# A change to a kernel

A Trainium2 kernel in Tile. Each change is traced through the code before it is run; then its result is given, and at the end why.

## The inputs

From the reference program:

~~~python
D_MODEL = 1024
BATCH = 1
SEQ = 2048
DEPTH = 1
CTX_LEN = 256
GRID_W = 64
N_BRANCH = 4
BR_W = 512
EPS = 1e-6
CONV_W = 4
DT_MIN = 1e-3
DT_MAX = 1e-1
HG_HEADS = 4
HG_DK = BR_W // HG_HEADS
HG_CHUNK = 64
S5_GROUP = 16
S5_GROUPS = BR_W // S5_GROUP
S5_STATE = 64
LRU_BLOCKS = 8
LRU_BW = BR_W // LRU_BLOCKS
LRU_C = 8.0
M2_HEADDIM = 64
M2_HEADS = BR_W // M2_HEADDIM
M2_GROUPS = 2
M2_HPG = M2_HEADS // M2_GROUPS
M2_STATE = 64
M2_CHUNK = 64
M2_XBC = BR_W + 2 * M2_GROUPS * M2_STATE
IN_SIZES = (BR_W,) * 9 + (M2_XBC, 2 * M2_HEADS, BR_W)
IN_SPLITS = tuple(sum(IN_SIZES[:i + 1]) for i in range(len(IN_SIZES) - 1))
IN_COLS = sum(IN_SIZES)
kernel_name = 'hybrid_gated_recurrent_flow_block'
_first_inputs = setup_inputs
_narrow_inputs = setup_inputs
~~~

The reference program's inputs, by name, type and shape:

~~~text
x: float32 [1, 2048, 1024]
c: float32 [1, 1024]
ctx: float32 [1, 256, 1024]
c_ctx: float32 [1024]
norm_w: float32 [1, 1024]
w_mod: float32 [1, 1024, 3072]
b_mod: float32 [1, 3072]
w_in: float32 [1, 1024, 5904]
hg_lb_logits: float32 [2, 2, 512]
hg_norm: float32 [1, 512]
s5_a_re: float32 [1, 2, 32, 64]
s5_a_im: float32 [1, 2, 32, 64]
s5_log_step: float32 [1, 2, 32]
s5_b_re: float32 [1, 32, 64, 16]
s5_b_im: float32 [1, 32, 64, 16]
s5_c_re: float32 [1, 32, 16, 64]
s5_c_im: float32 [1, 32, 16, 64]
s5_d: float32 [1, 512]
s5_w_glu: float32 [1, 512, 512]
s5_b_glu: float32 [1, 512]
lru_conv_w: float32 [1, 4, 512]
lru_conv_b: float32 [1, 512]
lru_gate_w: float32 [1, 2, 2, 8, 64, 64]
lru_gate_b: float32 [1, 2, 2, 8, 64]
lru_lam: float32 [1, 2, 512]
m2_conv_w: float32 [1, 4, 768]
m2_conv_b: float32 [1, 768]
m2_dt_bias: float32 [1, 2, 8]
m2_a_log: float32 [1, 2, 8]
m2_d: float32 [1, 8]
m2_norm: float32 [1, 512]
w_branch: float32 [1, 4, 512, 1024]
w_gate: float32 [1, 4, 1024, 1024]
b_gate: float32 [1, 4, 1024]
w_out: float32 [1, 1024, 1024]
final_norm: float32 [1024]
~~~

## The kernel

This version passes the check below. Parts that the changes do not touch are left out, as marked.

~~~python
from contextlib import ExitStack, contextmanager
import concourse.bass as bass
import concourse.bass_isa as bass_isa
import concourse.tile as tile
from concourse import mybir
from concourse.masks import make_identity
from concourse._compat import with_exitstack
F32 = mybir.dt.float32
F16 = mybir.dt.float16
I32 = mybir.dt.int32
AF = mybir.ActivationFunctionType
ALU = mybir.AluOpType
AX = mybir.AxisListType
PSUM = bass.MemoryType.PSUM
DRAM = bass.MemoryType.DRAM
P = 128
DM = 1024
KD = DM // P
NCTX = 256
NLAT = 2048
T = NCTX + NLAT
BW = 512
NCT = BW // P
CH = 64
EPS = 1e-6
SEG = 512
LSEG = [(NCTX + SEG * i, SEG) for i in range(NLAT // SEG)]
CSEG = (0, NCTX)
NF = 32
PV = {}
# ... lines 31 to 36 left out
NPV = _at
C_Q, C_I, C_FF, C_FB, C_ZA, C_SU, C_SZ, C_LX, C_LZ, C_XBC, C_MZ = 0, 4, 8, 12, 16, 20, 24, 28, 32, 36, 42
@with_exitstack
def hybrid_block(ctx: ExitStack, tc: tile.TileContext, x, ctxx, w_in, w_dt, w_mod, w_gate, w_branch, w_out, w_glu,
                 pv, lru_gw, s5_ld, s5_bc, m2_rows, m2_d, final_norm, out, dbg=None, parts="ABCD"):
    nc = tc.nc
    V, S, G, TE = nc.vector, nc.scalar, nc.gpsimd, nc.tensor
    cst = ctx.enter_context(tc.tile_pool(name="cst", bufs=1))
    wp = ctx.enter_context(tc.tile_pool(name="wp", bufs=2))
    tiny = ctx.enter_context(tc.tile_pool(name="tiny", bufs=3))
    hst = ExitStack()
    hp = hst.enter_context(tc.tile_pool(name="hp", bufs=1, side="right"))
    dr = ctx.enter_context(tc.tile_pool(name="dr", bufs=1, space=DRAM))
    pmm = ctx.enter_context(tc.tile_pool(name="pmm", bufs=2, space=PSUM))
    ident = cst.tile([P, P], F32, name="ident")
    make_identity(nc, ident)
    pvt = cst.tile([P, NPV], F32, name="pvt")
    nc.sync.dma_start(pvt, pv)
    def pcol(name, i=0, n=1):
        a, w = PV[name]
        return pvt[:, a + i:a + i + n]
    def ps(name):
        return pmm.tile([P, SEG], F32, tag="mm", name=name)
    def pow2_scale(mx, extra=None, tag="s"):
        g_ = tag if tag == "z" else ""
        ma = tiny.tile([P, 1], F32, tag="pa" + g_, name="pa")
        G.partition_all_reduce(ma, mx, P, bass_isa.ReduceOp.absmax)
        mb = tiny.tile([P, 1], F32, tag="pb" + g_, name="pb")
        V.tensor_scalar(mb, ma, 2.0 ** -100, None, ALU.max)
        e = tiny.tile([P, 1], I32, tag="pe" + g_, name="pe")
        V.tensor_scalar(e, mb.bitcast(I32), 0x7F800000, None, ALU.bitwise_and)
        sc = tiny.tile([P, 1], I32, tag="psc" + tag, name="psc")
        V.tensor_scalar(sc, e, -1, 268 << 23, ALU.mult, ALU.add)
        un = tiny.tile([P, 1], I32, tag="pun" + tag, name="pun")
        V.tensor_scalar(un, e, 1, -(14 << 23), ALU.mult, ALU.add)
        un = un.bitcast(F32)
        if extra is not None:
            u2 = tiny.tile([P, 1], F32, tag="pu2" + tag, name="pu2", bufs=8)
# ... lines 75 to 78 left out
    def later(n):
        p = tc.cur_priority
        tc.cur_priority = p + n
        yield
        tc.cur_priority = p
    def wload(src, kt, n, extra, dst=None, pool=None, bufs=2, tag=""):
        pool = pool or wp
        raw = pool.tile([P, KD * P], F32, tag="raw", name="raw", bufs=2 if pool is wp else 1)
        rv = raw[:, :kt * n]
        nc.sync.dma_start(rv, src.rearrange("p k c -> p (k c)"))
        if dst is None:
            hi = pool.tile([P, KD * P], F16, tag="whi", name="whi", bufs=bufs)
            lo = pool.tile([P, KD * P], F16, tag="wlo", name="wlo", bufs=bufs)
# ... lines 92 to 95 left out
        mx = tiny.tile([P, 1], F32, tag="mx" + tag, name="mx")
        S.activation(hi, rv, AF.Abs, accum_out=mx)
        sc, un = pow2_scale(mx, extra, tag=tag or "s")
        S.activation(hi, rv, AF.Copy, scale=sc)
        V.scalar_tensor_tensor(lo, rv, sc, hi, ALU.mult, ALU.subtract)
        return hi, lo, un
    def rsqrt(ms, f, root=False):
        n = ms.shape[1]
        def t(nm):
            return tiny.tile([P, n], F32, tag=f"nt{nm}{n}", name="nt" + nm, bufs=2)
# ... lines 106 to 119 left out
    def rounded(o, x, f):
        V.tensor_scalar(o, x, f, None, ALU.mult)
        V.tensor_scalar(o, o, 12582912.0, None, ALU.add)
        V.tensor_scalar(o, o, -12582912.0, None, ALU.add)
    def expx(pool, o, x):
        sh = list(x.shape)
        n, r, p = (pool.tile(sh, F32, tag=f"ex{i}{sh[1]}", name=f"ex{i}", bufs=1) for i in range(3))
# ... lines 127 to 133 left out
        k = pool.tile(sh, I32, tag=f"ex3{sh[1]}", name="ex3", bufs=1)
# ... lines 135 to 139 left out
    def softplus(pool, o, v, sign=1.0):
        sh = list(o.shape)
        def t(nm):
            return pool.tile(sh, F32, tag="sp" + nm, name="sp" + nm, bufs=1)
        av, e, d, z, p = t("a"), t("e"), t("d"), t("z"), t("p")
        V.tensor_scalar(av.bitcast(I32), v.bitcast(I32), 0x7FFFFFFF, None, ALU.bitwise_and)
        V.tensor_scalar(av, av, -1.0, None, ALU.mult)
        expx(pool, e, av)
        V.tensor_scalar(d, e, 2.0, None, ALU.add)
        V.reciprocal(d, d)
        V.tensor_tensor(d, d, e, ALU.mult)
        V.tensor_tensor(z, d, d, ALU.mult)
        V.tensor_scalar(p, z, 1.0 / 17, 1.0 / 15, ALU.mult, ALU.add)
        for m in (13, 11, 9, 7, 5, 3, 1):
            V.tensor_tensor(p, p, z, ALU.mult)
            V.tensor_scalar(p, p, 1.0 / m, None, ALU.add)
        V.tensor_tensor(p, p, d, ALU.mult)
        V.tensor_scalar(av, v, sign, 0.0, ALU.mult, ALU.max)
        V.scalar_tensor_tensor(o, p, 2.0, av, ALU.mult, ALU.add)
    def conv(o, xi, s, w, b):
        n = s[1]
        V.tensor_scalar(o, xi, w(1), b, ALU.mult, ALU.add)
        rl = n if s[0] == 0 else CH
        ov = o.rearrange("p (r c) -> p r c", c=rl)
        xv = xi.rearrange("p (r c) -> p r c", c=rl)
        for k in (0, 2, 3):
            sh = k - 1
            a, e = max(0, -sh), rl - max(0, sh)
            V.scalar_tensor_tensor(ov[:, :, a:e], xv[:, :, a + sh:e + sh], w(k), ov[:, :, a:e], ALU.mult, ALU.add)
    def skew(ap, nj, step):
        return bass.AP(ap.tensor, ap.offset, [[step, nj]] + [list(v) for v in ap.ap])
    tri = []
    for d in range(2):
        t_ = cst.tile([P, P], F32, name=f"tri{d}")
# ... lines 174 to 177 left out
    ones = cst.tile([P, P], F32, name="ones")
    G.memset(ones, 1.0)
    SL = 16
    NK = T // SL
    NKC = NCTX // SL
    NKL = NLAT // SL
    NGR = 32
    def s5_params():
        q_ = {}
        def keep(nm, shape, pool):
            q_[nm] = pool.tile(shape, F32, name="s5" + nm)
            return q_[nm]
# ... lines 190 to 196 left out
        def t32(nm):
            return s5t.tile([P, NGR], F32, name="s5" + nm)
        ld = s5t.tile([P, 3, NGR], F32, name="ld")
# ... lines 200 to 211 left out
        pw = s5t.tile([P, 2, 18, NGR], F32, name="s5pw")
# ... lines 213 to 226 left out
        ni_, odd, up = (s5t.tile([P, NGR], I32, name="s5i" + n_) for n_ in "abc")
# ... lines 228 to 268 left out
        def g16(ap):
            return ap.rearrange("p (g q) -> p g q", q=16)
# ... lines 271 to 297 left out
    if "B" in parts:
        s5d = s5ds.enter_context(tc.tile_pool(name="s5d", bufs=1))
        s5b = s5bs.enter_context(tc.tile_pool(name="s5b", bufs=1))
        s5u = s5bs.enter_context(tc.tile_pool(name="s5u", bufs=1))
        s5t = s5ts.enter_context(tc.tile_pool(name="s5t", bufs=1))
        with later(5000):
            s5q = s5_params()
    sil = cst.tile([P, 16], F32, name="sil")
    S.activation(sil, pvt[:, PV["c"][0]:PV["c"][0] + 16], AF.Silu)
    def silu_c(pool):
        o = pool.tile([P, KD, 32], F32, name="silc", bufs=1)
        V.memset(o, 0.0)
        V.tensor_copy(o[:, :, 0:2], sil.rearrange("p (b k) -> p k b", b=2))
        return o
    modv = cst.tile([P, 16, 2], F32, name="modv")
    hraw = [[hp.tile([P, 2, DM], F32, name=f"h{n_}{i}") for n_ in ("hi", "lo")] for i in range(4)]
    hlat = [[t_.rearrange("p a c -> p (a c)").bitcast(F16).rearrange("p (k t) -> p k t", k=KD) for t_ in h_] for h_ in hraw]
    mixc = ExitStack()
    hcp = mixc.enter_context(tc.tile_pool(name="hcp", bufs=1, side="right"))
    hctx = (hcp.tile([P, KD, NCTX], F16, name="hchi"), hcp.tile([P, KD, NCTX], F16, name="hclo"))
    gtd = dr.tile([DM], F32, name="gtd")
    def hseg(s):
        return hctx if s[0] == 0 else hlat[(s[0] - NCTX) // SEG]
    with tc.tile_pool(name="modp", bufs=1) as mp, tc.tile_pool(name="xp", bufs=1) as xp, \
            tc.tile_pool(name="pxt", bufs=4, space=PSUM) as pxt:
        def ld(nm):
            return mp.tile([P, 2, DM], F32, tag="ld", name=nm, bufs=6)
        def xnorm(s, room=None):
            xts, nb = [], s[1] // P
            src = ctxx if s[0] == 0 else x[s[0] - NCTX:s[0] - NCTX + s[1]]
            ss = tiny.tile([P, 4], F32, tag="ss4", name="ss4")[:, :nb]
            for j in range(nb):
# ... lines 330 to 333 left out
                sq = xp.tile([P, DM], mybir.dt.bfloat16, tag="sq", name="sq", bufs=1)
# ... lines 335 to 340 left out
            dg = xp.tile([P, 4, P], F32, tag="dg", name="dg", bufs=2)
# ... lines 342 to 357 left out
        mrow = mp.tile([P, SEG], F32, name="mrow")
# ... lines 359 to 364 left out
        aff = cst.tile([P, 2, KD, 2], F32, name="aff")
# ... lines 366 to 368 left out
        ab = tiny.tile([P, 2, KD, 2], F32, tag="ab", name="ab", bufs=1)
        V.tensor_scalar(ab.rearrange("p a k b -> p (a k b)").bitcast(I32), afl.bitcast(I32), 0x7FFFFFFF, None, ALU.bitwise_and)
        bd = tiny.tile([P, KD, 2], F32, tag="bd", name="bd", bufs=1)
        V.scalar_tensor_tensor(bd, ab[:, 0], 32.0, ab[:, 1], ALU.mult, ALU.add)
        mx = tiny.tile([P, 1], F32, tag="mx", name="mxh")
        V.tensor_reduce(mx, bd, AX.XY, ALU.max)
        sc, un = pow2_scale(mx, tag="h")
        undo_h = cst.tile([P, 1], F32, name="undo_h")
        V.tensor_copy(undo_h, un)
        affs = cst.tile([P, 2, KD, 2], F32, name="affs")
        V.tensor_scalar(affs.rearrange("p a k b -> p (a k b)"), afl, sc, None, ALU.mult)
        for si, s in enumerate([CSEG] + LSEG):
# ... lines 381 to 389 left out
            for k in range(KD):
                pt = pxt.tile([P, SEG], F32, tag="xt", name="pt")
# ... lines 392 to 397 left out
                hf = xp.tile([P, SEG], F32, tag="hf", name="hf", bufs=3)
# ... lines 399 to 401 left out
        pg = pxt.tile([P, SEG], F32, tag="xt", name="pgt")
# ... lines 403 to 410 left out
        row = xp.tile([P, SEG], F32, tag="hf", name="row", bufs=3)
        S.copy(row, pg)
        sel = mp.tile([P, 2], F32, name="sel")
        V.tensor_tensor(sel, ident[:, 0:64:32], ident[:, 64:128:32], ALU.add)
        for i in range(2):
            pg = pxt.tile([P, SEG], F32, tag="xt", name="pgt")
# ... lines 417 to 419 left out
            grow = xp.tile([1, SEG], F32, tag="hf", name="grow", bufs=3)
            S.copy(grow, pg[0:1, :])
            nc.sync.dma_start(gtd[None, i * SEG:i * SEG + SEG], grow)
    s5ts.close()
    def proj(w, s, out, t0=0, n=None):
        wh, wl, _ = w
        hh, hl = hseg(s)
        n = s[1] if n is None else n
        hh, hl = hh[:, :, t0:t0 + n], hl[:, :, t0:t0 + n]
        for k in range(KD):
            TE.matmul(out, wh[:, k, :], hh[:, k, :], start=(k == 0), stop=False)
            TE.matmul(out, wh[:, k, :], hl[:, k, :], start=False, stop=False)
            TE.matmul(out, wl[:, k, :], hh[:, k, :], start=False, stop=(k == KD - 1))
    yd = [dr.tile([P, NCT, NLAT], F32, name=f"yd{k}") for k in range(4)]
    ysums = cst.tile([P, 32], F32, name="ysums")
    ysum = [ysums[:, a:b] for a, b in ((0, 16), (16, 20), (20, 24), (24, 32))]
    HT, QT = T // 2, T // 4
    def lru(zl):
        with tc.tile_pool(name="lru", bufs=1) as lp, tc.tile_pool(name="lrup", bufs=4, space=PSUM) as pl:
            nsp = lp.tile([P, 8], F32, name="nsp")
            softplus(lp, nsp, pcol("lru_lam", 0, 8), -1.0)
            na = lp.tile([P, 8], F32, name="na")
            V.tensor_scalar(na, nsp, -8.0, None, ALU.mult)
            pa = lp.tile([P, 8], F32, name="pa8")
            V.tensor_scalar(pa, nsp, 8.0, None, ALU.mult)
            hq = [slice(64 * i, 64 * i + 64) for i in range(2)]
            gws = [lp.tile([P, 16, 64], F32, tag=t_, name="gws" + t_, bufs=2) for t_ in "ra"]
            gwh = [lp.tile([P, 16, 64], F16, name=f"gwh{i}") for i in range(2)]
            gwl = lp.tile([P, 16, 64], F16, name="gwl")
            mxw = tiny.tile([P, 2], F32, tag="mxw", name="mxw", bufs=1)
# ... lines 450 to 453 left out
            mx = tiny.tile([P, 1], F32, tag="mx", name="mxw1")
            V.tensor_reduce(mx, mxw, AX.X, ALU.add)
            gsc, un = pow2_scale(mx, tag="w")
            gun = lp.tile([P, 1], F32, name="gun")
# ... lines 458 to 461 left out
            for ct in range(NCT):
                wx = wload(w_in[C_LX + ct], KD, P, undo_h)
                mxs = tiny.tile([P, 5], F32, tag="mxx", name="mxx", bufs=2)
                xc = lp.tile([P, T], F32, tag="xc", name="xc")
                for s in [CSEG] + LSEG:
# ... lines 467 to 469 left out
                    xr = lp.tile([P, SEG], F32, tag="xr", name="xr", bufs=2)
# ... lines 471 to 474 left out
                mx = tiny.tile([P, 1], F32, tag="mx", name="mxx1")
                V.tensor_reduce(mx, mxs, AX.X, ALU.add)
                xsc, xun = pow2_scale(mx, gun, tag="x")
                xhl = [lp.tile([P, T], F16, tag=f"xhl{i}", name=f"xhl{i}") for i in range(2)]
# ... lines 479 to 484 left out
                with tc.manual_schedule(engines={mybir.EngineType.Activation}):
                    for d in (1, 0):
                        r = rs[d] = lp.tile([P, T], F32, tag="r", name="r", bufs=2)
                        i = is_[d] = lp.tile([P, T], F32, tag="i", name="i", bufs=3)
                        for gi, g in ((0, r), (1, i)):
                            for s in [CSEG] + LSEG:
                                n = s[1]
                                pg = pl.tile([P, SEG], F32, tag="pg", name="pg")
# ... lines 493 to 500 left out
                    for d in (1, 0):
                        ci = d * 4 + ct
                        a, r = lp.tile([P, T], F32, tag="a", name="a", bufs=2), rs[d]
# ... lines 504 to 506 left out
                        for h in qv:
                            a2 = lp.tile([P, QT], F32, tag="a2", name="a2")
# ... lines 509 to 527 left out
    def hgrn(zqq, zqz):
        with tc.tile_pool(name="hg", bufs=1) as lp, tc.tile_pool(name="hg2", bufs=1) as l2, tc.tile_pool(name="hgp", bufs=1, space=PSUM) as pl:
            def small(nm):
                return lp.tile([P, 8], F32, name=nm)
# ... lines 532 to 543 left out
            rst = lp.tile([P, NCTX], F32, name="rst")
            V.memset(rst, 1.0)
            V.memset(rst.rearrange("p (c j) -> p c j", j=32)[:, :, 0:1], 0.0)
            atd = dr.tile([2, NLAT // SEG, P, 4, P], F32, name="atd")
            pa = pl.tile([P, 4, P], F32, name="pa")
            V.memset(pa, 0.0)
            for hd in range(NCT):
                wi = wload(w_in[C_I + hd], KD, P, undo_h)
                vts = {}
                for s in [CSEG] + LSEG[::-1]:
# ... lines 554 to 562 left out
                    vts[s] = l2.tile([P, 4, P], F32, tag="vt", name="vt", bufs=6)
                    S.activation(vts[s][:, :nb].rearrange("p a b -> p (a b)"), pv_[:, :s[1]], AF.Copy, scale=wi[2])
                qt = l2.tile([P, NLAT], F32, tag="qt", name="qt")
                nc.sync.dma_start(qt, zqq[hd])
                S.activation(qt, qt, AF.Silu)
                ob = lp.tile([P, NLAT // P, P], F32, tag="ob", name="ob")
                for d in (1, 0):
# ... lines 570 to 572 left out
                    kf = l2.tile([P, T], F32, tag="kf", name="kf", bufs=2)
# ... lines 574 to 580 left out
                    bf = l2.tile([P, T], F32, tag="bf", name="bf", bufs=2)
# ... lines 582 to 587 left out
                    for s in order:
# ... lines 589 to 597 left out
                        d32 = tiny.tile([P, 16], F32, tag="d32", name="d32")[:, :n32]
                        S.activation(d32, be, AF.Exp)
                        d64 = tiny.tile([P, 8], F32, tag="d64", name="d64")[:, :n32 // 2]
                        V.tensor_tensor(d64, d32[:, 0::2], d32[:, 1::2], ALU.mult)
                        dec = tiny.tile([P, 4], F32, tag="dec", name="dec")[:, :nb]
                        V.tensor_tensor(dec, d64[:, 0::2], d64[:, 1::2], ALU.mult)
                        kh = l2.tile([P, SEG], F32, tag="kh", name="kh", bufs=2)[:, :n]
# ... lines 605 to 607 left out
                        if lat:
                            mid = tiny.tile([P, 16], F32, tag="mid", name="mid")
                            V.tensor_scalar(mid, be, 0.5, None, ALU.mult)
                            dd = l2.tile([P, SEG], F32, tag="dd", name="dd", bufs=2)
                            V.tensor_tensor(dd.rearrange("p (c j) -> p c j", j=32), bv, mid[:, :, None].to_broadcast([P, n32, 32]), ALU.subtract)
                            q = qt[:, t0:t0 + n]
                            qa = l2.tile([P, SEG], F32, tag="qa", name="qa", bufs=2)
# ... lines 615 to 640 left out
                        pk = pl.tile([P, SEG], F32, tag="pk", name="pk", bufs=1)
                        for i in range(nb):
                            TE.transpose(pk[:, i * P:(i + 1) * P], kh[:, i * P:(i + 1) * P], ident)
                        kt = lp.tile([P, 4, P], F32, tag="kt", name="kt", bufs=2)
                        S.copy(kt[:, :nb].rearrange("p a b -> p (a b)"), pk[:, :n])
                        if lat:
                            at = lp.tile([P, 4, P], F32, tag="att", name="att", bufs=2)
# ... lines 648 to 650 left out
                            else:
                                ab = lp.tile([P, 4, P], F32, tag="atb", name="atb", bufs=2)
                                nc.sync.dma_start(ab, atd[hd % 2, t0 // SEG])
                                V.tensor_tensor(at, at, ab, ALU.add)
                            po = pl.tile([P, 4, P], F32, tag="po", name="po")
                        pkv = pl.tile([P, 4, P], F32, tag="pkv", name="pkv")
# ... lines 657 to 659 left out
                        for blk in blks:
# ... lines 661 to 664 left out
                            ns = lp.tile([P, P], F32, tag="st", name="st", bufs=6)
# ... lines 666 to 677 left out
                for j in range(4):
                    zt = l2.tile([P, SEG], F32, tag="dd" if j < 2 else "kh", name="zt", bufs=2)
# ... lines 680 to 683 left out
                ms = tiny.tile([P, 16], F32, tag="ms", name="ms")
                for j in range(4):
                    sq = l2.tile([P, 4, P], F32, tag="qa", name="sq", bufs=2)
# ... lines 687 to 689 left out
                for j in range(4):
# ... lines 691 to 693 left out
                    pt = pl.tile([P, SEG], F32, tag="pk", name="pot", bufs=1)
# ... lines 695 to 699 left out
    NB = T // P
    def mamba(zm):
        NG = 2
        RW = BW + P
        rdr = dr.tile([NB, 2, 16, P], F32, name="rdr")
        sdr = dr.tile([NLAT // P, P, 256], F32, name="sdr")
        xbd = dr.tile([NB, P, RW], F32, name="xbd")
        xfd = dr.tile([NCT, P, NLAT], F32, name="xfd")
        def bch(ap, n):
            return ap[:, :, None].to_broadcast([P, ap.shape[1], n])
        with tc.tile_pool(name="mam", bufs=1) as lp:
            bT = lp.tile([P, T], F32, name="bT")
            cT = lp.tile([P, NG, NLAT], F32, name="cT")
            cjx = lp.tile([P, 2, NB, 8, 2], F32, name="cjx")
            ldt = lp.tile([P, NB, 16], F32, name="ldt")
            wxf = lp.tile([P, 2, NB, 8], F32, name="wxf")
            decs = lp.tile([P, 2, NB, 4], F32, name="decs")
            dcol = lp.tile([P, NCT], F32, name="dcol")
            for i in range(2):
                nc.sync.dma_start(dcol[64 * i:64 * i + 64], m2_d[i::2].partition_broadcast(64))
            def state(st, d, b, xb):
                wx = lp.tile([P, 8, 64], F32, tag="wx", name="wx", bufs=2)
                V.tensor_tensor(wx, xb[:, 0:BW].rearrange("p (h e) -> p h e", h=8), bch(wxf[:, d, b], 64), ALU.mult)
                pk = ps("pst")[:, 0:256]
                wv = wx.rearrange("p h e -> p (h e)")
                for g in range(NG):
                    TE.matmul(pk[64 * g:64 * g + 64, :], xb[:, BW + 64 * g:BW + 64 * g + 64], wv[:, 256 * g:256 * g + 256], start=True, stop=True)
                ns = lp.tile([P, 256], F32, tag="mst", name="mst", bufs=3)
                if st is None:
                    V.tensor_copy(ns, pk)
                else:
                    V.tensor_tensor(ns.rearrange("p (h e) -> p h e", h=4), st.rearrange("p (h e) -> p h e", h=4), bch(decs[:, d, b], 64), ALU.mult)
                    V.tensor_tensor(ns, ns, pk, ALU.add)
                return ns
            with tc.tile_pool(name="mam0", bufs=1) as l1, tc.tile_pool(name="mamp0", bufs=2, space=PSUM) as pl:
                wd = wload(w_dt, KD, 16, undo_h)
                pd = pl.tile([P, NB, 16], F32, tag="pd", name="pd", bufs=1)
# ... lines 737 to 745 left out
                rows = l1.tile([P, 32], F32, name="rows")
                nc.sync.dma_start(rows, m2_rows.partition_broadcast(P))
                dtr = l1.tile([P, NB * 16], F32, name="dtr")
                V.scalar_tensor_tensor(dtr.rearrange("p (a b) -> p a b", b=16), pd, wd[2], rows[:, None, 0:16].to_broadcast([P, NB, 16]), ALU.mult, ALU.add)
                dtv = l1.tile([P, NB, 16], F32, name="dtv")
# ... lines 751 to 753 left out
                na = l1.tile([P, 16], F32, name="mna")
                expx(l1, na, rows[:, 16:32])
                da = l1.tile([P, 2, NB, 8], F32, name="mda")
# ... lines 757 to 759 left out
                half = l1.tile([P, P], F32, name="half")
# ... lines 761 to 764 left out
                cums = l1.tile([P, NB, 2, 16], F32, name="cums")
                neg = l1.tile([P, NB, 8], F32, name="neg")
                for d in range(2):
                    past = l1.tile([P, P], F32, tag="past", name="past", bufs=2)
                    V.tensor_tensor(past, ones, tri[d], ALU.subtract)
                    past64 = l1.tile([P, P], F32, tag="past64", name="past64", bufs=2)
                    V.tensor_tensor(past64, past, half, ALU.mult)
                    trih = l1.tile([P, P], F32, tag="trih", name="trih", bufs=2)
# ... lines 773 to 775 left out
                    def sums(m):
                        pc = pl.tile([P, NB * 8], F32, tag="pc", name="pcum", bufs=2)
                        TE.matmul(pc, m, dv, start=True, stop=True)
                        return pc.rearrange("p (b h) -> p b h", h=8)
# ... lines 780 to 794 left out
                for b0 in range(0, NB, 4):
                    nb = min(4, NB - b0)
                    cr = l1.tile([32, 4, P], F32, tag="cr", name="cr", bufs=2)
                    px = pl.tile([P, SEG], F32, tag="pc", name="pcr", bufs=2)
# ... lines 799 to 803 left out
            with tc.tile_pool(name="mam1", bufs=2) as l1, tc.tile_pool(name="mamp1", bufs=2, space=PSUM) as pl:
                ws = []
                for c in range(6):
                    wh = l1.tile([P, KD, P], F16, name=f"mwh{c}", bufs=1)
                    wl = l1.tile([P, KD, P], F16, name=f"mwl{c}", bufs=1)
                    un = l1.tile([P, 1], F32, name=f"mun{c}", bufs=1)
# ... lines 810 to 812 left out
                for s in [CSEG] + LSEG[::-1]:
                    n = s[1]
                    b0, nb = s[0] // P, n // P
                    rows = l1.tile([P, 4, RW], F32, tag="xbr", name="xbr")
                    for c in range(6 if s[0] else 5):
                        pq = ps("pxbc")
                        proj(ws[c], s, pq[:, :n])
                        xr = l1.tile([P, SEG], F32, tag="xr", name="xr")
                        S.activation(xr[:, :n], pq[:, :n], AF.Copy, scale=ws[c][2])
                        xc = l1.tile([P, SEG], F32, tag="xc", name="xc")
                        conv(xc[:, :n], xr[:, :n], s, lambda k: pcol("m2_cw", k * 6 + c), pcol("m2_cb", c))
                        if c < 4:
                            dst = l1.tile([P, SEG], F32, tag="xs", name="xs")[:, :n]
# ... lines 826 to 837 left out
                        if c < 5:
                            pk = pl.tile([P, SEG], F32, tag="pk", name="pxk")
# ... lines 840 to 849 left out
            with tc.tile_pool(name="mam2", bufs=2) as l2, tc.tile_pool(name="mamp2", bufs=1, space=PSUM) as pl:
                def xload(b):
                    xb = l2.tile([P, RW], F32, tag="xb", name="xb", bufs=4)
                    nc.sync.dma_start(xb, xbd[b])
                    return xb
# ... lines 855 to 857 left out
                for b in range(2, NB):
# ... lines 859 to 861 left out
                    if pi == 0:
                        pair = slice(t0, t0 + 2 * P)
                        zt = l2.tile([P, NCT, 2 * P], F32, tag="ztk", name="ztk")
                        nc.sync.dma_start(zt, zm[:, :, pair].rearrange("c p t -> p c t"))
                        xf = l2.tile([P, NCT, 2 * P], F32, tag="xf", name="xf")
                        nc.sync.dma_start(xf, xfd[:, :, pair].rearrange("c p t -> p c t"))
                    xb = xload(b)
                    sg = l2.tile([P, NG, 256], F32, tag="sg", name="sg")
                    pS = [pl.tile([P, P], F32, tag=f"psc{g}", name=f"psc{g}") for g in range(NG)]
                    rc = l2.tile([P, NG, 4, P], F32, tag="rc", name="rc")
                    for g in range(NG):
                        own, other = slice(64 * g, 64 * g + 64), slice(64 - 64 * g, 128 - 64 * g)
                        TE.matmul(pS[g], bT[own, b * P:b * P + P], cT[own, g, t0:t0 + P], start=True, stop=True)
                        nc.sync.dma_start(sg[other, g], sdr[b - 2, own])
                        S.copy(sg[own, g], st[own])
                        for d, q in ((0, own), (1, other)):
                            nc.sync.dma_start(rc[q, g].rearrange("p h i -> p (h i)"),
                                              rdr[b, 1, d * 8 + 4 * g:d * 8 + 4 * g + 4, :].rearrange("h i -> (h i)").partition_broadcast(64))
                    rcf = rc.rearrange("p g h i -> p (g h i)")
                    S.activation(rcf, rcf, AF.Exp)
                    V.tensor_tensor(rc, rc, cT[:, :, None, t0:t0 + P].to_broadcast([P, NG, 4, P]), ALU.mult)
                    xv = xb[:, 0:BW].rearrange("p (h e) -> p h e", h=8)
                    py = [pl.tile([P, 2, P], F32, tag=f"py{g}", name=f"py{g}") for g in range(NG)]
                    ws = []
                    for d in range(2):
                        rb = l2.tile([P, 8, P], F32, tag="rb", name="rb", bufs=4)
                        nc.sync.dma_start(rb.rearrange("p h i -> p (h i)"), rdr[b, 0, d * 8:d * 8 + 8, :].rearrange("h i -> (h i)").partition_broadcast(P))
                        sm = l2.tile([P, NG, P], F32, tag="sm", name="sm", bufs=2)
                        for g in range(NG):
                            V.tensor_tensor(sm[:, g], pS[g], tri[d], ALU.mult)
# ... lines 892 to 900 left out
                    for g in range(NG):
                        for u in range(2):
                            for i in range(2):
                                h = 4 * g + 2 * u + i
                                TE.matmul(py[g][64 * i:64 * i + 64, u, :], xv[:, h, :], ws[0][:, h, :], start=True, stop=False)
                            for i in range(2):
                                h4 = 2 * u + i
                                TE.matmul(py[g][64 * i:64 * i + 64, u, :], sg[:, g, h4 * 64:h4 * 64 + 64], rc[:, g, h4, :], start=False, stop=True)
                    if b != NB - 1:
                        st = state(st, 0, b, xb)
                    for c in range(NCT):
                        V.scalar_tensor_tensor(xf[:, c, ps_], xf[:, c, ps_], dcol[:, c:c + 1], py[c // 2][:, c % 2, :], ALU.mult, ALU.add)
# ... lines 913 to 922 left out
                    ss = tiny.tile([P, 2], F32, tag="mss", name="mss")
                    V.tensor_copy(ss, pm[:, 0:2])
                    r = rsqrt(ss, 1.0 / BW)
                    dg = l2.tile([P, 2, P], F32, tag="mdg", name="mdg", bufs=1)
# ... lines 927 to 934 left out
    def zproj(ws, name, fn=AF.Copy, ahead=99):
        zd = dr.tile([len(ws), P, NLAT], F32, name="zd" + name)
        for c, w in enumerate(ws):
            w = wload(w, KD, P, undo_h, pool=zq, bufs=zbufs, tag="z")
            for s in LSEG:
                t0 = s[0] - NCTX
                pz = zpp.tile([P, SEG], F32, tag="zp", name="zp")
                with later(1 << 20):
                    proj(w, s, pz)
                zo = zq.tile([P, SEG], F32, tag="zo", name="zo", bufs=2)
                if c < ahead:
                    S.activation(zo, pz, fn, scale=w[2])
                else:
                    V.tensor_scalar(zo, pz, w[2], None, ALU.mult)
                nc.sync.dma_start(zd[c, :, t0:t0 + SEG], zo)
        return zd
    gates = {}
    def gproj(keys, name):
        zd = zproj([w_gate[k, do] for k, do in keys], name, ahead=4 * KD - 2)
        for c, key in enumerate(keys):
            gates[key] = zd[c]
    def s5(q_, zs5):
        usd = dr.tile([NGR, SL, 16, NK], F32, name="usd")
        ysd = dr.tile([SL, BW, NKL], F32, name="ysd")
        wsd = dr.tile([NGR // 4, P, 31 * 16 + 16], F32, name="wsd")
        pwc, ccx, btp, a4, pwp, btx = (q_[n_] for n_ in ("pwc", "ccx", "btp", "a4", "pwp", "btx"))
        def uload(lp, g):
            ug = lp.tile([P, 2, NK], F32, tag="ug", name="ug", bufs=3)
            nc.sync.dma_start(ug, usd[g].rearrange("(t j) q k -> (j q) t k", t=2))
            return ug
        def outer(lp, pw_, x3, n, g, nm, into, bufs):
            o = lp.tile([P, 2, n * 16], F32, tag="o" + nm, name="o" + nm, bufs=bufs)
            t_ = lp.tile([P, 2, n * 16], F32, tag="ot", name="ot", bufs=1)
            sh = [P, 2, n, 16]
            a0, a1 = (pw_[:, c, 0:n, g][:, None, :, None].to_broadcast(sh) for c in range(2))
            xg = x3[:, :, g * 16:g * 16 + 16]
            b0, b1 = (xg[:, 1:3], xg[:, 0:2]) if into else (xg[:, 0:2][:, ::-1], xg[:, 1:3][:, ::-1])
            b0, b1 = (b_[:, :, None, :].to_broadcast(sh) for b_ in (b0, b1))
            V.tensor_tensor(o.rearrange("p c (s q) -> p c s q", q=16), a0, b0, ALU.mult)
            V.tensor_tensor(t_.rearrange("p c (s q) -> p c s q", q=16), a1, b1, ALU.mult)
            V.tensor_tensor(o, o, t_, ALU.add)
            return o
        vst = ExitStack()
        vv = vst.enter_context(tc.tile_pool(name="s5v", bufs=1, side="right")).tile([P, NK, 2, NGR], F32, name="vv")
        def chain(h):
            gs = slice(h * 16, h * 16 + 16)
            for k in range(1, NK):
                t_ = s5d.tile([P, 2, 2, 16], F32, tag="sq1", name="sq1", bufs=2)
                V.tensor_tensor(t_, a4[:, :, :, gs], vv[:, k - 1, :, gs][:, None].to_broadcast([P, 2, 2, 16]), ALU.mult)
                V.tensor_tensor(vv[:, k, :, gs], vv[:, k, :, gs], t_[:, :, 0], ALU.add)
                V.tensor_tensor(vv[:, k, :, gs], vv[:, k, :, gs], t_[:, :, 1], ALU.add)
        with tc.tile_pool(name="s5i", bufs=2) as lp, tc.tile_pool(name="s5ip", bufs=1, space=PSUM) as pl:
            for ct in range(NCT):
                w = wload(w_in[C_SU + ct], KD, P, undo_h)
                us = s5u.tile([P, SL, NK], F32, tag="us", name="us")
# ... lines 990 to 997 left out
                for g in range(8 * ct, 8 * ct + 8):
                    ug = uload(lp, g)
                    fb = outer(lp, pwp, btx, 16, g, "fb", True, 2)
                    pf = pl.tile([P, 2, 2, P], F32, tag="pf", name="pf", bufs=2)
# ... lines 1002 to 1004 left out
                    fs = lp.tile([P, 2, 2, P], F32, tag="fs", name="fs", bufs=2)
                    S.copy(fs.rearrange("p a b c -> p (a b c)"), pf.rearrange("p a b c -> p (a b c)"))
                    pv_ = pl.tile([P, 2, NK], F32, tag="pv", name="pv", bufs=2)
# ... lines 1008 to 1016 left out
        with tc.tile_pool(name="s5o", bufs=2) as lp, tc.tile_pool(name="s5op", bufs=1, space=PSUM) as pl:
            chain(1)
            pw_ = pl.tile([P, 31 * 16], F32, name="pwk")
            V.memset(pw_, 0.0)
            for g0 in range(0, NGR, 4):
                cas = [outer(lp, pwc, ccx, 18, g0 + i, f"ca{i}", False, 2) for i in range(4)]
                h64 = g0 // 4 % 2 * 64
                dsel = lp.tile([P, 64], F32, tag="dsel", name="dsel", bufs=1)
# ... lines 1025 to 1034 left out
                wk = lp.tile([P, 31 * 16], F32, tag="wk", name="wk", bufs=1)
                S.copy(wk, pw_)
                nc.sync.dma_start(wsd[g0 // 4, :, 0:496], wk)
                for i in range(4):
# ... lines 1039 to 1041 left out
                    tt = lp.tile([P, 384], F32, tag="tt", name="tt", bufs=3)
                    nc.sync.dma_start(tt, skew(wsd[g0 // 4, 32 * i:32 * i + 16, 0:384], 8, 16))
                    sg = lp.tile([P, 2, NKL], F32, tag="sgs", name="sgs", bufs=2)
                    S.copy(sg[0:64].rearrange("p c k -> p k c"), vv[0:64, NKC - 1:NK - 1, :, g])
                    S.copy(sg[64:128].rearrange("p c k -> p k c"), vv[64:128, NKC - 1:NK - 1, :, g][:, ::-1])
                    py = pl.tile([P, 2, NKL], F32, tag="pys", name="pys", bufs=2)
# ... lines 1048 to 1054 left out
                    yo = lp.tile([P, 2, NKL], F32, tag="yo", name="yo")
# ... lines 1056 to 1060 left out
        with tc.tile_pool(name="s5e", bufs=1) as lp, tc.tile_pool(name="s5ep", bufs=2, space=PSUM) as pl:
            yb = lp.tile([P, NCT, NKL, SL], F32, name="yb")
            wg = []
            for ct in range(NCT):
                d_ = (lp.tile([P, NCT, P], F16, name=f"wgh{ct}"), lp.tile([P, NCT, P], F16, name=f"wgl{ct}"))
                w = wload(w_glu[ct], NCT, P, None, dst=d_)
                u = lp.tile([P, 1], F32, name=f"ug{ct}")
                V.tensor_copy(u, w[2])
                wg.append((w[0], w[1], u))
            for jb in range(4):
                js = slice(jb * 4, jb * 4 + 4)
                yv = lp.tile([P, NCT, 4, NKL], F32, tag="yv", name="yv", bufs=2)
# ... lines 1073 to 1076 left out
                mx = tiny.tile([P, 1], F32, tag="mx", name="mxg")
                V.tensor_reduce(mx, yf, AX.X, ALU.max, apply_absolute_value=True)
                sc, un = pow2_scale(mx, tag="g")
                gh = lp.tile([P, NCT, SEG], F16, tag="gh", name="gh")
                gl = lp.tile([P, NCT, SEG], F16, tag="gl", name="gl")
                S.activation(gh.rearrange("p a b -> p (a b)"), yf, AF.Copy, scale=sc)
                V.scalar_tensor_tensor(gl.rearrange("p a b -> p (a b)"), yf, sc, gh.rearrange("p a b -> p (a b)"), ALU.mult, ALU.subtract)
                for ct in range(NCT):
                    pg = pl.tile([P, SEG], F32, tag="pgl", name="pgl")
# ... lines 1086 to 1089 left out
                    ub = tiny.tile([P, 1], F32, tag="ub", name="ubg", bufs=8)
                    V.tensor_tensor(ub, un, wg[ct][2], ALU.mult)
                    sg = lp.tile([P, SEG], F32, tag="sge", name="sge", bufs=2)
                    S.activation(sg, pg, AF.Sigmoid, bias=pcol("s5_b_glu", ct), scale=ub)
                    V.tensor_tensor(yb[:, ct, :, js].rearrange("p k j -> p j k"), yv[:, ct], sg.rearrange("p (j k) -> p j k", j=4), ALU.mult)
            for ct in range(NCT):
                z = lp.tile([P, NLAT], F32, tag="z5", name="z5", bufs=2)
# ... lines 1097 to 1100 left out
    wod = dr.tile([2, P, KD, DM], F16, name="wod")
    uno = cst.tile([P, 1], F32, name="uno")
    yhd = [dr.tile([2, P, NCT, NLAT], F16, name=f"yhd{k}") for k in range(4)]
    uny = {}
    def split_out(src, scale, hi, lo):
        raw = wp.tile([P, KD * P], F32, tag="raw", name="raws", bufs=2)
        sv = raw if src.ndim == 2 else raw.rearrange("p (a b) -> p a b", b=SEG)
        nc.sync.dma_start(sv, src)
        th = wp.tile([P, KD * P], F16, tag="whi", name="sph", bufs=2)
        tl = wp.tile([P, KD * P], F16, tag="wlo", name="spl", bufs=2)
        S.activation(th, raw, AF.Copy, scale=scale)
        V.scalar_tensor_tensor(tl, raw, scale, th, ALU.mult, ALU.subtract)
        for o, t in ((hi, th), (lo, tl)):
            nc.sync.dma_start(o, t if src.ndim == 2 else t.rearrange("p (a b) -> p a b", b=SEG))
    def ysplit(k):
        mxy = tiny.tile([P, 1], F32, tag="mx", name="mxy")
        V.tensor_reduce(mxy, ysum[k], AX.X, ALU.add)
        sc, un = pow2_scale(mxy, tag="y")
        scy = cst.tile([P, 2], F32, name=f"scy{k}")
# ... lines 1120 to 1127 left out
    def wout_split():
        mxs = cst.tile([P, KD], F32, name="mxs")
        for f in range(KD):
            raw = wp.tile([P, KD * P], F32, tag="raw", name="rawo", bufs=2)
            nc.sync.dma_start(raw, w_out[:, f, :])
            wb_ = wp.tile([P, KD * P], F16, tag="whi", name="wo", bufs=2)
            S.activation(wb_, raw, AF.Abs, accum_out=mxs[:, f:f + 1])
            yield
        mxo = tiny.tile([P, 1], F32, tag="mx", name="mxo")
# ... lines 1137 to 1142 left out
    def step(n):
        for _ in zip(range(n), steps):
            pass
    def beside():
        for k in brs[:-2]:
            yield from ysplit(k)
        yield from wout_split()
        for k in brs[-2:-1]:
            yield from ysplit(k)
    steps = beside()
    zqs = ExitStack()
    zq = zqs.enter_context(tc.tile_pool(name="zq", bufs=2, side="right"))
    zpp = zqs.enter_context(tc.tile_pool(name="zpp", bufs=2, space=PSUM))
    def win(c0):
        return [w_in[c0 + c] for c in range(NCT)]
    zbufs = 2
    brs = [k for k in (1, 2, 3, 0) if "ABCD"[k] in parts]
    early = [(brs[-1], do) for do in range(KD)] + [(k, do) for do in range(KD) for k in brs[:-1]]
    zs5 = zproj(win(C_SZ), "s", AF.Silu) if "B" in parts else None
    zlru = zproj(win(C_LZ), "l", AF.Silu) if "C" in parts else None
    zmam = zproj(win(C_MZ), "m", AF.Silu) if "D" in parts else None
    zhq = zproj(win(C_Q), "q") if "A" in parts else None
    zhz = zproj(win(C_ZA), "z") if "A" in parts else None
    gproj(early[:NF], "g")
    if "B" in parts:
# ... lines 1168 to 1172 left out
    if "A" in parts:
# ... lines 1174 to 1180 left out
    with tc.tile_pool(name="gp", bufs=1) as gp, tc.tile_pool(name="yp", bufs=4) as yp, tc.tile_pool(name="mgp", bufs=1) as mgp, \
            tc.tile_pool(name="pbr", bufs=3, space=PSUM) as pbr:
        macc = [mgp.tile([P, KD, SEG], F32, name=f"macc{i}") for i in range(4)]
        msum = [gp.tile([P, KD], F32, name=f"msum{i}") for i in range(4)]
        def yload(k, tb):
            yh = yp.tile([P, NCT, SEG], F16, tag="yh", name="yh")
            yl = yp.tile([P, NCT, SEG], F16, tag="yl", name="yl")
            for i, t in enumerate((yh, yl)):
                nc.sync.dma_start(t, yhd[k][i][:, :, tb * SEG:(tb + 1) * SEG])
            return yh, yl
        def wbload(k, do, pool, bufs, tag=""):
            wb = wload(w_branch[k, do], NCT, P, None, dst=(
                pool.tile([P, NCT, P], F16, tag="wbh" + tag, name="wbh", bufs=bufs), pool.tile([P, NCT, P], F16, tag="wbl" + tag, name="wbl", bufs=bufs)))
            ub = pool.tile([P, 1], F32, tag="ub" + tag, name="ub", bufs=bufs)
            V.tensor_tensor(ub, wb[2], uny[k], ALU.mult)
            return wb[0], wb[1], ub
        def branch(k, do, tb, y, wb, wg):
            yh, yl = y
            sg = gp.tile([P, SEG], F32, tag="sg", name="sg", bufs=3)
# ... lines 1200 to 1206 left out
            pb = pbr.tile([P, SEG], F32, tag="pb", name="pb")
# ... lines 1208 to 1219 left out
        def order(k):
            rest = [do for do in range(KD) if (k, do) not in gates]
            return rest[:1] + [do for do in range(KD) if (k, do) in gates] + rest[1:]
        def weights(k, do):
            return None if (k, do) in gates else wload(w_gate[k, do], KD, P, undo_h), wbload(k, do, gp, 2)
        nw = weights(brs[0], order(brs[0])[0])
# ... lines 1226 to 1245 left out
        with tc.tile_pool(name="op", bufs=2, side="right") as op, tc.tile_pool(name="po", bufs=3, space=PSUM) as po:
# ... lines 1247 to 1249 left out
            def output(tb):
                mx = tiny.tile([P, 1], F32, tag="mx", name="mxm")
                V.tensor_reduce(mx, msum[tb], AX.X, ALU.add)
                sc, un = pow2_scale(mx, uno, tag="m")
                for j in range(SEG // P):
                    mh = op.tile([P, KD, P], F16, tag="mh", name="mh")
                    ml = op.tile([P, KD, P], F16, tag="ml", name="ml")
# ... lines 1257 to 1260 left out
                    xt = op.tile([P, DM], F32, tag="xr", name="xr", bufs=1)
                    nc.sync.dma_start(xt, x[t0:t0 + P, :])
                    ot = op.tile([P, DM], F32, tag="ot", name="ot")
                    ss = tiny.tile([P, 2], F32, tag="ss", name="sso")
                    for hf in range(2):
                        cs = slice(hf * 512, hf * 512 + 512)
                        pt = po.tile([P, SEG], F32, tag="po", name="pot")
# ... lines 1268 to 1276 left out
                    v = tiny.tile([P, 1], F32, tag="sv", name="svo")
# ... lines 1278 to 1280 left out
                    r = tiny.tile([P, 1], F32, tag="sr", name="sro")
# ... lines 1282 to 1286 left out
            for tb in range(4):
                for do in range(KD):
                    branch(k, do, tb, ys[tb], wbs[do], None)
                if tb == 0:
                    wo = [[op.tile([P, 2, DM], F16, name=f"wo{i}{j}", bufs=1) for j in range(4)] for i in range(2)]
# ... lines 1292 to 1294 left out
                    gtb = op.tile([P, DM], F32, name="gtb", bufs=1)
                    nc.sync.dma_start(gtb, gtd.partition_broadcast(P))
                    fnb = op.tile([P, DM], F32, name="fnb", bufs=1)
# ... lines 1298 to 1303 left out
    def c(a):
        return np.ascontiguousarray(a)
    def cols(a):
        return np.asarray(a).reshape(-1, P).T
# ... lines 1308 to 1334 left out
_OUTS = [((NLAT, DM), "float32")]
def kernel(**inputs):
# ... lines 1337 to 1343 left out
    for name, a in layout({k: _np.asarray(v) for k, v in inputs.items()}).items():
        arrays[f"in_{name}_dram"] = a
        args.append(nc.dram_tensor(f"in_{name}_dram", a.shape, _mybir.dt.from_np(a.dtype), kind="ExternalInput").ap())
    for i, (shape, dtype) in enumerate(_OUTS):
        dt = _mybir.dt.from_np(_np.dtype(dtype))
        args.append(nc.dram_tensor(f"out_{i}_dram", shape, dt, kind="ExternalOutput").ap())
# ... lines 1350 to 1354 left out
~~~

## The check

Each version is built for the chip and then run in the instruction-level simulator with its race detector on. The run must end, and the outputs must be finite and agree with the reference within bounds. A version can fail by a data race, a semaphore race, a deadlock, NaN or inf, wrong values, a read of memory that it has not written, or a refusal by the build. The simulator fills memory that was never written with NaN and refuses most reads of bytes that still belong to an earlier tile. Tile gives a tile its slot at its first write; tiles of one tag take their slots in the order in which the code first writes them, while other ready work may be reordered; a deadlock over slots is found when the kernel is built. The race detector takes semaphore waits and drains, with what follows from them, as order. Queue order serves between TensorE's matmuls and transposes, except in the row-tile case below; on another engine it does not order a compute instruction's write after an earlier compute instruction's read, whatever the distance. It also counts as data races, when nothing orders them, two engines on one PSUM bank and 32-partition quadrant, reads included; two matmuls from different row tiles of one tiling mode into one bank and quadrant; and two Pool instructions in which different Q7 cores both read or both write the same 16 partitions, the cores being counted from each operand's start partition. A wait on an engine's compute instruction covers its earlier compute instructions. Most reads of SBUF or PSUM bytes last written under another tensor's name are refused, padding included.

## Change 1, to the kernel above

~~~diff
--- before.py
+++ after.py
@@ -27,6 +27,7 @@
 LSEG = [(NCTX + SEG * i, SEG) for i in range(NLAT // SEG)]
 CSEG = (0, NCTX)
 NF = 32
+NF1 = 20
 PV = {}
 _at = 0
 for _n, _w in (("norm_w", 8), ("b_mod", 24), ("c", 8), ("c_ctx", 8), ("lb", 16), ("hg_norm", 4),
@@ -435,7 +436,7 @@
     ysum = [ysums[:, a:b] for a, b in ((0, 16), (16, 20), (20, 24), (24, 32))]
     HT, QT = T // 2, T // 4
     def lru(zl):
-        with tc.tile_pool(name="lru", bufs=1) as lp, tc.tile_pool(name="lrup", bufs=4, space=PSUM) as pl:
+        with tc.tile_pool(name="lru", bufs=1) as lp, tc.tile_pool(name="lrup", bufs=3, space=PSUM) as pl:
             nsp = lp.tile([P, 8], F32, name="nsp")
             softplus(lp, nsp, pcol("lru_lam", 0, 8), -1.0)
             na = lp.tile([P, 8], F32, name="na")
@@ -867,11 +868,11 @@
                         nc.sync.dma_start(xf, xfd[:, :, pair].rearrange("c p t -> p c t"))
                     xb = xload(b)
                     sg = l2.tile([P, NG, 256], F32, tag="sg", name="sg")
-                    pS = [pl.tile([P, P], F32, tag=f"psc{g}", name=f"psc{g}") for g in range(NG)]
+                    pS = pl.tile([P, NG, P], F32, tag="psc", name="psc")
                     rc = l2.tile([P, NG, 4, P], F32, tag="rc", name="rc")
                     for g in range(NG):
                         own, other = slice(64 * g, 64 * g + 64), slice(64 - 64 * g, 128 - 64 * g)
-                        TE.matmul(pS[g], bT[own, b * P:b * P + P], cT[own, g, t0:t0 + P], start=True, stop=True)
+                        TE.matmul(pS[:, g], bT[own, b * P:b * P + P], cT[own, g, t0:t0 + P], start=True, stop=True)
                         nc.sync.dma_start(sg[other, g], sdr[b - 2, own])
                         S.copy(sg[own, g], st[own])
                         for d, q in ((0, own), (1, other)):
@@ -881,14 +882,13 @@
                     S.activation(rcf, rcf, AF.Exp)
                     V.tensor_tensor(rc, rc, cT[:, :, None, t0:t0 + P].to_broadcast([P, NG, 4, P]), ALU.mult)
                     xv = xb[:, 0:BW].rearrange("p (h e) -> p h e", h=8)
-                    py = [pl.tile([P, 2, P], F32, tag=f"py{g}", name=f"py{g}") for g in range(NG)]
+                    py = pl.tile([P, NG, 2, P], F32, tag="py", name="py", bufs=2)
                     ws = []
                     for d in range(2):
                         rb = l2.tile([P, 8, P], F32, tag="rb", name="rb", bufs=4)
                         nc.sync.dma_start(rb.rearrange("p h i -> p (h i)"), rdr[b, 0, d * 8:d * 8 + 8, :].rearrange("h i -> (h i)").partition_broadcast(P))
                         sm = l2.tile([P, NG, P], F32, tag="sm", name="sm", bufs=2)
-                        for g in range(NG):
-                            V.tensor_tensor(sm[:, g], pS[g], tri[d], ALU.mult)
+                        V.tensor_tensor(sm, pS, tri[d][:, None, :].to_broadcast([P, NG, P]), ALU.mult)
                         r2 = rb.rearrange("p h (a i) -> p (h a) i", a=2)
                         V.tensor_tensor(r2, r2, bch(cjx[:, d, b].rearrange("p h a -> p (h a)"), 64), ALU.subtract)
                         rbf = rb.rearrange("p h i -> p (h i)")
@@ -902,14 +902,14 @@
                         for u in range(2):
                             for i in range(2):
                                 h = 4 * g + 2 * u + i
-                                TE.matmul(py[g][64 * i:64 * i + 64, u, :], xv[:, h, :], ws[0][:, h, :], start=True, stop=False)
+                                TE.matmul(py[64 * i:64 * i + 64, g, u, :], xv[:, h, :], ws[0][:, h, :], start=True, stop=False)
                             for i in range(2):
                                 h4 = 2 * u + i
-                                TE.matmul(py[g][64 * i:64 * i + 64, u, :], sg[:, g, h4 * 64:h4 * 64 + 64], rc[:, g, h4, :], start=False, stop=True)
+                                TE.matmul(py[64 * i:64 * i + 64, g, u, :], sg[:, g, h4 * 64:h4 * 64 + 64], rc[:, g, h4, :], start=False, stop=True)
                     if b != NB - 1:
                         st = state(st, 0, b, xb)
                     for c in range(NCT):
-                        V.scalar_tensor_tensor(xf[:, c, ps_], xf[:, c, ps_], dcol[:, c:c + 1], py[c // 2][:, c % 2, :], ALU.mult, ALU.add)
+                        V.scalar_tensor_tensor(xf[:, c, ps_], xf[:, c, ps_], dcol[:, c:c + 1], py[:, c // 2, c % 2, :], ALU.mult, ALU.add)
                     if pi == 0:
                         continue
                     y = xf
@@ -949,8 +949,8 @@
                 nc.sync.dma_start(zd[c, :, t0:t0 + SEG], zo)
         return zd
     gates = {}
-    def gproj(keys, name):
-        zd = zproj([w_gate[k, do] for k, do in keys], name, ahead=4 * KD - 2)
+    def gproj(keys, name, ahead):
+        zd = zproj([w_gate[k, do] for k, do in keys], name, ahead=ahead)
         for c, key in enumerate(keys):
             gates[key] = zd[c]
     def s5(q_, zs5):
@@ -1004,7 +1004,7 @@
                             TE.transpose(pf[:, kt, c, :], fb[:, c, kt * P:kt * P + P], ident)
                     fs = lp.tile([P, 2, 2, P], F32, tag="fs", name="fs", bufs=2)
                     S.copy(fs.rearrange("p a b c -> p (a b c)"), pf.rearrange("p a b c -> p (a b c)"))
-                    pv_ = pl.tile([P, 2, NK], F32, tag="pv", name="pv", bufs=2)
+                    pv_ = pl.tile([P, 2, NK], F32, tag="pv", name="pv", bufs=1)
                     for c in range(2):
                         for kt in range(2):
                             TE.matmul(pv_[:, c], fs[:, kt, c], ug[:, kt], start=(kt == 0), stop=(kt == 1))
@@ -1152,7 +1152,8 @@
     steps = beside()
     zqs = ExitStack()
     zq = zqs.enter_context(tc.tile_pool(name="zq", bufs=2, side="right"))
-    zpp = zqs.enter_context(tc.tile_pool(name="zpp", bufs=2, space=PSUM))
+    zps = ExitStack()
+    zpp = zps.enter_context(tc.tile_pool(name="zpp", bufs=3, space=PSUM))
     def win(c0):
         return [w_in[c0 + c] for c in range(NCT)]
     zbufs = 2
@@ -1163,13 +1164,16 @@
     zmam = zproj(win(C_MZ), "m", AF.Silu) if "D" in parts else None
     zhq = zproj(win(C_Q), "q") if "A" in parts else None
     zhz = zproj(win(C_ZA), "z") if "A" in parts else None
-    gproj(early[:NF], "g")
+    gproj(early[:NF1], "g", 99)
     if "B" in parts:
         s5(s5q, zs5)
     if "C" in parts:
         lru(zlru)
     if "D" in parts:
         mamba(zmam)
+    zps.close()
+    zpp = zqs.enter_context(tc.tile_pool(name="zpp2", bufs=2, space=PSUM))
+    gproj(early[NF1:NF], "h", NF - NF1 - 2)
     if "A" in parts:
         hgrn(zhq, zhz)
     step(99)
~~~

### Trace

1. Hunks in order.
- `NF1 = 20`: new constant.
- `lrup` bufs 4 to 3: tag `pg`, one PSUM bank fewer.
- `pS`: two tiles `psc0`, `psc1` of [128,128] fp32 become one tile `psc` of [128,2,128]; the matmul writes `pS[:, g]`.
- `py`: two tiles [128,2,128] become one tile [128,2,2,128] with bufs=2.
- `sm`: two VectorE multiplies become one, with `tri[d]` broadcast.
- `py` matmuls and the `xf` update are re-indexed.
- `gproj` gains the argument `ahead`.
- `pv` bufs 2 to 1 in `s5ip`.
- `zpp` moves to the new stack `zps`, bufs 2 to 3.
- The first `gproj` takes `early[:20]`; after `mamba`, `zps.close()`, new pool `zpp2` (bufs 2), second `gproj` on `early[20:32]` with ahead 10.

2. PSUM banks. There are 8, and each PSUM tile is padded to a bank. `pmm` holds 2 (tag `mm`) throughout. `zpp` holds 3, so 5 are standing until `zps.close()`, against 4 before.
- `s5ip`: `pf` [128,2,2,128] is 2048 B, 2 bufs; `pv` [128,2,144] is 1152 B, 1 buf. 5+2+1 = 8. Before: 4+2+2 = 8.
- `s5op`: `pwk` 1984 B, 1 bank; `pys` 1024 B, 2 bufs. 5+3 = 8. Lines 1025 to 1034 and 1048 to 1054 are left out.
- `s5ep`: `pgl` 2, total 7.
- `lrup`: 5+3 = 8.
- `mamp0`: `pd` 18·16·4 = 1152 B, 1 bank; `pc` 2. Total 8.
- `mamp1`: `pk` 2, total 7.
- `mamp2`: `psc` 1024 B, 1 bank; `py` 2·2·128·4 = 2048 B, 2 bufs. 5+3 = 8; before 4+4 = 8. The allocation of `pm` is in left-out lines 913 to 922; the change keeps the same total either way.
- `hgp`: `pa`, `pk`, `po`, `pkv` are 4 banks, plus 2 and 2 for `zpp2`: 8, as before.
The printed tiles fit in every phase, mostly exactly.

3. Fewer slots: can `pg` or `pv` deadlock? One `pg` is taken per segment, inside the `gi`, `s` loops; its readers are in left-out lines 493 to 500. One `pv_` is taken per group `g` and filled by four matmuls. The printed lines show no case of two `pv_` tiles or four `pg` tiles needed at once. With bufs=1, group g+1's first matmul waits for the release of group g's tile.

4. The merged `pS`. The write is `TE.matmul(pS[:, g], bT[own, b * P:b * P + P], cT[own, g, t0:t0 + P], start=True, stop=True)` with `own = slice(64 * g, 64 * g + 64)`.
- First trip, b=2, g=0: operands on partitions 0..63, K=64, M=128, N=128. Output: partitions 0..127, bytes 0..511 of the tile.
- b=2, g=1: operands on partitions 64..127. Output: partitions 0..127, bytes 512..1023 of the same tile.
- Middle trip b=10 and last trip b=17: the same pair, only the columns of `bT` and `cT` move.
The tile is 1024 B per partition, so both outputs lie in one 2 KiB bank, on all four quadrants. The Trainium skill, TensorE: Matmul & The Clock Gate, states that the row position of a tile follows the partition where the operands start. So g=0 is row tile 0 and g=1 is row tile 64, both 64 rows by 128 columns: the same tiling mode.

5. Is the pair ordered by anything but the queue? The instructions traced between the two matmuls are the DMA into `sg[other, g]`, `S.copy(sg[own, g], st[own])` and the DMAs into `rc`. None runs on TensorE and none feeds the g=1 matmul. Its inputs `bT` and `cT` were finished in the `mam1` phase. The slot wait for `psc` (bufs=1) is met at the tile's first write, g=0; it waits on the previous trip's `sm` readers, not on anything between g=0 and g=1. The first reader of `pS` is now `V.tensor_tensor(sm, pS, tri[d]...)`, which needs both halves and comes after both. No semaphore wait on the g=0 matmul stands before the g=1 matmul, so only TensorE queue order links them. The check states that this order does not serve across row tiles, and counts two matmuls from different row tiles of one mode into one bank and quadrant as a data race. The Trainium skill, PSUM — Partial Sum Buffer, says different row tiles may not use one bank at once, that software has to synchronise them, and that the collision was measured. The removed lines kept `psc0` and `psc1` as two live tiles in separate banks; that separation goes with them. The conflict exists from b=2.

6. Values of `pS`, race aside. The g=1 `start=True` clears written-bits over the bank, not data, and g=0's group is already closed with `stop=True`. Bytes 0..511 stay intact. The `sm` multiply has one PSUM input, and `tri[d][:, None, :]` broadcasts [128,128] to [128,2,128], matching `sm`. Legal for VectorE.

7. The merged `py`. Do its groups disturb each other? All operands (`xv[:, h, :]`, `ws[0][:, h, :]`, `sg[:, g, ...]`, `rc[:, g, h4, :]`) start at partition 0 with K=128, so there is one row tile. For (g,u)=(0,0): i=0 starts on partitions 0..63, i=1 on 64..127, different quadrants, columns 0..127; both then accumulate and stop. (0,1) uses columns 128..255, (1,0) 256..383, (1,1) 384..511. Each later start clears only bits of finished groups, since matmuls complete in program order. The read `py[:, c // 2, c % 2, :]` for c=0..3 maps to (0,0), (0,1), (1,0), (1,1), as before, and follows all 16 matmuls of the trip. Trip b+1 writes the other slot, another bank. Sound.

8. The split `gproj`. `early` has 8 + 24 = 32 keys; `[:20]` and `[20:32]` cover them all, and `gates` is complete before `order` and `weights` read it. DRAM names `zdg` and `zdh` differ, and each `zd[c]` is written in four segments before any read. In the second call c=0..9 use ScalarE, c=10,11 use VectorE, the same last two as with the old ahead of 30. `zproj` reads `zpp` from the enclosing scope, so the rebinding takes effect. `zpp` is closed after the mamba pools and before `zpp2` opens, which keeps PSUM pools in stack order above `pmm`. Tags `raw`, `whi`, `zo` in `zq` continue in written order. Lines 1174 to 1180, where `zqs` may close, are left out.

9. Weighing. The space counts reach 8 banks without passing it, and no printed line forms a slot cycle, so the build is expected to succeed; the reduced bufs leave a small chance of a refusal in unseen lines. The row-tile pair of step 5 is structural: it holds on every schedule that puts no wait between the two matmuls, and no line supplies one. The forecast is a data race, reported at the `pS[:, 1]` matmul of the first `mam2` trip, against the `pS[:, 0]` matmul in the same bank.

Verdict before the run: it fails with a data race (chance of passing: 7 in 100).

### Result

The version failed with a data race.

~~~text
PsumBankConflict: PSUM bank conflict (core 0): PE WRITE(psc_14248) and the earlier PE WRITE(psc_14248) both use PSUM bank 5, partitions 0-31, and nothing orders them: the earlier instruction is PE instruction #10899 and engine PE is only synchronized with PE instructions through #10898. PSUM collision: two Tensor Engine matmuls from different row tiles (stationary operands at SBUF partitions 0 and 64, tiling mode 64x128) write the same PSUM bank quadrant (partitions 0-127 and 0-127) without ordering. The PE array runs different row tiles of one tiling mode concurrently; on trn2 this is NRT error 1004 (PSUM_COLLISION) at 4 or more fp32 columns per matmul and silently wrong sums at 1-2 columns.
Prior Instruction I-14250 :  PE Matmult wait:S[Activation_49]>=829 out=[dt.float32@psc_14248_set:[[256, 128], [1, 128]]] in=[dt.float32@cT_11906_set:[[4096, 64], [1, 128]], dt.float32@bT_11905_set+256:[[2304, 64], [1, 128]]] start_tensor_calc=True stop_tensor_calc=True tile_size=(64, 128) tile_position=(0, 0) 
Current Instruction I-14255 :  PE Matmult wait:S[Activation_49]>=833 out=[dt.float32@psc_14248_set+128:[[256, 128], [1, 128]]] in=[dt.float32@cT_11906_set+264192:[[4096, 64], [1, 128]], dt.float32@bT_11905_set+147712:[[2304, 64], [1, 128]]] start_tensor_calc=True stop_tensor_calc=True tile_size=(64, 128) tile_position=(64, 0)  update:S[PE_49]++1
~~~

## Trying a fix

Step 5 found this: the message's two writes of `psc_14248` in bank 5, row positions 0 and 64, tiling mode 64x128, are `pS[:, 0]` and `pS[:, 1]`. Separate banks cure it; the merged `py` gives up its second slot to pay for one.

~~~diff
--- before.py
+++ after.py
@@ -869,9 +869,9 @@
                     xb = xload(b)
                     sg = l2.tile([P, NG, 256], F32, tag="sg", name="sg")
-                    pS = pl.tile([P, NG, P], F32, tag="psc", name="psc")
+                    pS = [pl.tile([P, P], F32, tag=f"psc{g}", name=f"psc{g}") for g in range(NG)]
                     rc = l2.tile([P, NG, 4, P], F32, tag="rc", name="rc")
                     for g in range(NG):
                         own, other = slice(64 * g, 64 * g + 64), slice(64 - 64 * g, 128 - 64 * g)
-                        TE.matmul(pS[:, g], bT[own, b * P:b * P + P], cT[own, g, t0:t0 + P], start=True, stop=True)
+                        TE.matmul(pS[g], bT[own, b * P:b * P + P], cT[own, g, t0:t0 + P], start=True, stop=True)
                         nc.sync.dma_start(sg[other, g], sdr[b - 2, own])
                         S.copy(sg[own, g], st[own])
@@ -883,5 +883,5 @@
                     V.tensor_tensor(rc, rc, cT[:, :, None, t0:t0 + P].to_broadcast([P, NG, 4, P]), ALU.mult)
                     xv = xb[:, 0:BW].rearrange("p (h e) -> p h e", h=8)
-                    py = pl.tile([P, NG, 2, P], F32, tag="py", name="py", bufs=2)
+                    py = pl.tile([P, NG, 2, P], F32, tag="py", name="py", bufs=1)
                     ws = []
                     for d in range(2):
@@ -889,5 +889,6 @@
                         nc.sync.dma_start(rb.rearrange("p h i -> p (h i)"), rdr[b, 0, d * 8:d * 8 + 8, :].rearrange("h i -> (h i)").partition_broadcast(P))
                         sm = l2.tile([P, NG, P], F32, tag="sm", name="sm", bufs=2)
-                        V.tensor_tensor(sm, pS, tri[d][:, None, :].to_broadcast([P, NG, P]), ALU.mult)
+                        for g in range(NG):
+                            V.tensor_tensor(sm[:, g], pS[g], tri[d], ALU.mult)
                         r2 = rb.rearrange("p h (a i) -> p (h a) i", a=2)
                         V.tensor_tensor(r2, r2, bch(cjx[:, d, b].rearrange("p h a -> p (h a)"), 64), ALU.subtract)
~~~

Two live tiles never share a bank, so the 64-row matmuls no longer meet. The printed count in `mamp2` is 5 + 2 + 1 = 8. With one `py` slot, the next trip's first `py` matmul waits for the four `xf` updates, which need nothing later, so no cycle appears. The phases after `mam2`, with `zps.close()` and `zpp2`, may still hide a second fault, and `pm` is likely in `pmm`. Chance of passing: 86 in 100.

The patched version passed the check.

The run confirms the cure in the simulator; the patched version was not run on a chip. The two score matmuls now write separate banks, with no wait added between them. Given up are the single `sm` multiply and the second `py` slot, so the next trip's `py` matmuls wait for this trip's `xf` updates. That `pm` is likely in `pmm` remains a guess at left-out lines.

## Why change 1 failed

The rule that decides the case is in the check and in the Trainium skill, PSUM — Partial Sum Buffer: matmuls from different row tiles of one tiling mode must not write one bank and quadrant unordered. Before the change the separate tags `psc0` and `psc1` protected these lines, as two live tiles in two banks. A chip would be harmed: that page reports error 1004 from 4 fp32 columns, and these matmuls write 128 (chip not run).

The trace in hindsight. The forecast of the trace was right, and steps 4 and 5 decided it. Step 5 did not list the ScalarE wait that the second matmul carries; the message shows that it gives no order against the g=0 matmul. Steps 2, 3 and 8 rested partly on left-out lines: `pm`, the readers of `pg`, the closing of `zqs`. The failing version was built and run as far as the race, which settles the doubts over its 8-bank totals and over a slot deadlock. The patched version keeps the merged `py` with one buffer, so step 7's grouping holds in the simulator; `bufs=2` was not run to the end. The run of the patched version showed no second fault.

To carry over. When PSUM tiles are merged to save banks, check the start partition of the operands of every matmul that writes the merged tile; matmuls of one tiling mode from different row tiles must not write one bank and 32-partition quadrant with only queue order between them: separate banks or quadrants cure it, and so does more than queue order, such as a semaphore wait.
